# # Two transformer layers with LRU, pooling, attention and gated feed-forward

A Trainium2 kernel in Tile, and a series of changes to it. Each change is traced through the code, then its result is given.

The kernel walks one plan of weight chunks, modulation rows (`ada`) and kept weights in order; `fill` prefetches them by DMA, ScalarE makes the high part of each chunk outside `WHOLE` and VectorE or GpSimd the low part. `queue` holds the halves back, so up to three wait in `halves` before `consume` hands the oldest to its `s_...` routine, whose matmuls accumulate in eight PSUM banks. Each `consume` raises `self.now` by one and first issues the work that `later` registered for that step, such as evacuations and the pool and LRU stages. Bank use follows the `busy` set, the three side banks, or direct indices in `start_work`, `s_mix`, `s_out1` and `s_ffa`. Overlapping accesses are ordered by generated semaphores (two TensorE accesses to one tile by queue order only) according to the order in which the code issues them.

## The inputs

The reference program's inputs, by name, type and shape:

~~~text
x: float32 [1, 256, 2048]
c: float32 [1, 2048]
w_ada: float32 [1, 2048, 12288]
b_ada: float32 [1, 12288]
g_norm_mix: float32 [1, 2048]
w_in: float32 [1, 2048, 3072]
w_conv: float32 [1, 4, 1024]
b_conv: float32 [1, 1024]
w_rg_a: float32 [1, 16, 64, 64]
b_rg_a: float32 [1, 1024]
w_rg_i: float32 [1, 16, 64, 64]
b_rg_i: float32 [1, 1024]
lru_lambda: float32 [1, 1024]
w_pool: float32 [1, 4, 256, 256]
ls_pool: float32 [1, 4, 256]
w_out: float32 [1, 2048, 2048]
g_norm_ffn: float32 [1, 2048]
w_ffn_gate: float32 [1, 2048, 5632]
w_ffn_up: float32 [1, 2048, 5632]
w_ffn_down: float32 [1, 5632, 2048]
g_norm_final: float32 [2048]
attn_norm_w_2: float32 [1, 2048]
w_in_2: float32 [1, 2048, 11264]
ret_norm_w_2: float32 [1, 1024]
w_ret_up_2: float32 [1, 1024, 2048]
w_moba_up_2: float32 [1, 1024, 2048]
w_out_2: float32 [1, 2048, 2048]
ffn_norm_w_2: float32 [1, 2048]
w_ffn_up_2: float32 [1, 2048, 11264]
conv_w_2: float32 [1, 3, 11264]
conv_b_2: float32 [1, 11264]
w_ffn_down_2: float32 [1, 5632, 2048]
final_norm_w_2: float32 [2048]
~~~

## The kernel

This version passes the check below. Parts that the changes do not touch are left out, as marked.

~~~python
import math
from collections import deque
from contextlib import ExitStack
import numpy as np
import concourse.bass as bass
import concourse.tile as tile
from concourse import mybir
from concourse._compat import with_exitstack
P = 128
T = 256
D = 2048
KT = D // P
F = mybir.dt.float32
R = mybir.dt.float32r
AF = mybir.ActivationFunctionType
OP = mybir.AluOpType
EPS = 1e-6
NH = 44
PARTS = ((0, 24), (24, 44))
SETS = PARTS[0][1] // 4
LRU_START = 8
GROUPS = ((0,), (1,), (2, 3), (4, 5), (6, 7))
AHEAD = 3
POOL_ORDER = (3, 2, 1, 0)
POOL_SHARE = {"gr": 2, "out1": 2, "ffa": 2, "down1": 4, "gate1": 4, "up1": 4}
WHOLE = {"mix"}
ADA_GR = (0, 0, 1, 0, 1, 1, 1, 1)
ADA_OUT = (1, 1, 1, 1, 1, 1, 1, 1, 1, 1, 1, 1, 0, 1, 1, 1)
ADA_FF = (1, 1, 1, 0) * 9 + (0,) * 12
POOL_WINDOWS = (2, 4, 8, 16)
SH1, SC1, GT1, SH2, SC2, GT2 = range(6)
VEC = {}
def _vec_layout():
    n = 0
    for name, cols in (("b_ada", 96), ("g_norm_mix", 16), ("g_norm_ffn", 16), ("g_norm_final", 16),
                       ("attn_norm_w_2", 16), ("ffn_norm_w_2", 16), ("final_norm_w_2", 16),
                       ("w_conv", 32), ("b_conv", 8), ("b_rg_a", 8), ("b_rg_i", 8),
                       ("lru_lambda", 8), ("ls_pool", 8), ("ret_norm_w_2", 8),
                       ("conv_w_2", 264), ("conv_b_2", 88)):
        VEC[name] = (n, cols)
        n += cols
    return n
NVEC = _vec_layout()
def col_chunk(w, m, kts=range(KT)):
    return [(w, k, m) for k in kts]
def down_tiles(w, h0, h1):
    first = [(w, k, m) for ks in (range(h0, h1 - 4), range(h1 - 4, h1)) for m in range(4) for k in ks]
    return first + [(w, k, m) for m in range(4, 16) for k in range(h0, h1)]
def make_plan():
    plan = []
    w = plan.append
    ada = deque([GT1 * 16 + k for k in range(16)])
    for k in range(KT):
        ada.append(SC2 * 16 + k)
        ada.append(SH2 * 16 + k)
    ada.extend(GT2 * 16 + k for k in range(16))
    def some_ada(n=1, upto=None):
        while ada and (n > 0 or upto in ada):
            w(("ada", ada.popleft()))
            n -= 1
    for k in range(KT):
# ... lines 62 to 64 left out
            gates = (("keep", "gates", None, [("w_rg_a", t, 0) for t in range(8)] + [("w_rg_i", t, 0) for t in range(8)]))
        w(("w", "mix", k, [("w_in", k, m) for m in (*range(8), *range(16, 24))]))
    pools = (("keep", "pool", None, [("w_pool", 4 * g + 2 * c + d, 0) for g in range(4) for c in range(2) for d in range(2)]))
    for m in range(8):
        some_ada(ADA_GR[m])
        w(("w", "gr", m, col_chunk("w_in", 8 + m)))
        if m in (2, 4):
            plan.append(pools if m == 2 else gates)
    pool = [8 + 2 * g + c for g in POOL_ORDER for c in range(2)]
    flat = [("w_out", k, m) for ks in (pool, range(8)) for m in range(16) for k in ks]
    for c in range(16):
        some_ada(ADA_OUT[c], SH2 * 16 + 1 if c == 15 else None)
        w(("w", "out1", c, flat[16 * c:16 * c + 16]))
    chunks = []
    for group in GROUPS:
        chunks += [(p, s, group) for s in range(SETS) for p in group]
    for c, (p, s, group) in enumerate(chunks):
        ahead = max(q for q, _, _ in chunks[:c + 3])
        some_ada(ADA_FF[c], SH2 * 16 + 2 * ahead + 1)
        w(("w", "ffa", (p, s, group), [(n, k, 4 * s + j) for k in (2 * p, 2 * p + 1) for n in ("w_ffn_gate", "w_ffn_up")
                                       for j in range(4)]))
    for part, (h0, h1) in enumerate(PARTS):
        for j in range(h0, h1):
            if part == 0:
                break
            w(("w", "gate1", j, col_chunk("w_ffn_gate", j)))
            w(("w", "up1", j, col_chunk("w_ffn_up", j)))
        flat = down_tiles("w_ffn_down", h0, h1)
        for c in range(0, len(flat), 16):
            some_ada()
            w(("w", "down1", (part, c), flat[c:c + 16]))
    W = "w_in_2"
    for h in range(8):
# ... lines 98 to 121 left out
    for part, (h0, h1) in enumerate(PARTS):
# ... lines 123 to 125 left out
        flat = down_tiles("w_ffn_down_2", h0, h1)
        for c in range(0, len(flat), 16):
            w(("w", "down2", (part, c), flat[c:c + 16]))
    return plan
class Tiles:
    def __init__(self, kern, name, hl):
        self.kern, self.name, self.hl, self.units, self.done = kern, name, hl, {}, set()
        self.per = 2 if hl else 4
    def unit(self, i):
        if i not in self.units:
            shape, dt = ([P, 2, 2 * T], R) if self.hl else ([P, 4, T], F)
            self.units[i] = self.kern.unit(shape, dt, self.name)
        return self.units[i]
    def put(self, k, done=True):
        if done:
            self.done.add(k)
        return self.unit(k // self.per)[:, k % self.per]
    def __getitem__(self, k):
        while k not in self.done:
            self.kern.advance()
        return self.unit(k // self.per)[:, k % self.per]
    def pair(self, k, parts=P):
        self[k], self[k + 1]
        return self.unit(k // self.per)[:parts, k % self.per:k % self.per + 2]
class Kernel:
    def __init__(self, ctx, tc, ins, out):
        self.tc, self.nc, self.ins, self.out = tc, tc.nc, ins, out
        self.plan = make_plan()
        pool = lambda name, bufs, **k: ctx.enter_context(tc.tile_pool(name=name, bufs=bufs, **k))
        self.consts = pool("consts", 1)
        self.raws = pool("raws", 4)
        self.whs = pool("whs", 5)
        self.wls = pool("wls", 4)
        self.unit_pool = pool("units", 24)
        self.tmps = pool("tmps", 8)
        self.tmps2 = pool("tmps2", 4)
        self.tiny = pool("tiny", 12)
        self.accs = pool("accs", 2)
        psum = pool("psum", 1, space=bass.MemoryType.PSUM)
        ctx.enter_context(tc.manual_schedule())
        self.banks = [psum.tile([P, 512], F, name=f"bank{i}") for i in range(8)]
        self.main_i = self.side_i = 0
        self.pending = []
        self.side = deque()
        self.busy = set()
        self.now = self.order = 0
        self.ob, self.sg, self.mr = {}, {}, {}
        self.ffn_ready, self.waiting = False, []
        self.lru_done, self.raw_gel = False, []
    def unit(self, shape, dtype=F, name="unit"):
        return self.unit_pool.tile(shape, dtype, tag="unit", name=name)
    def tmp(self, n=T, name="tmp"):
        return (self.tmps if n <= T else self.tmps2).tile([P, n], F, tag="tmp", name=name)
    def hl(self, name):
        return Tiles(self, name, True)
    def f32(self, name):
        return Tiles(self, name, False)
    def tin(self, n, name="tin"):
        return self.tiny.tile([P, n], F, tag=f"tiny{n}", name=name)
    def main_bank(self):
        i = self.main_i % 5
        while i in self.busy:
            self.advance()
        self.busy.add(i)
        self.main_i += 1
        return self.banks[i]
    def free(self, *banks):
        self.busy -= {i for i, b in enumerate(self.banks) if any(b is c for c in banks)}
    def side_bank(self):
        b = self.banks[5 + self.side_i % 3]
        self.side_i += 1
        return b
    def v(self, name, i=None, n=1):
        o, c = VEC[name]
        if i is None:
            return self.vec[:, o:o + c]
        return self.vec[:, o + i:o + i + n]
    def mm(self, out, lhsT, rhs, start, stop):
        self.nc.tensor.matmul(out, lhsT, rhs, start=start, stop=stop, skip_group_check=True)
    def later(self, n, *stages, when=None):
        def run():
            if when is not None and not when():
                self.push(1, run)
                return
            stages[0]()
            if len(stages) > 1:
                self.later(1, *stages[1:])
        self.push(n, run)
    def push(self, n, fn):
        self.order += 1
        self.pending.append((self.now + n, self.order, fn))
    def advance(self, needed=True):
        assert self.pending or not needed
        self.now += 1
        self.run_due()
    def run_due(self):
        while True:
            due = sorted((p for p in self.pending if p[0] <= self.now), key=lambda p: p[:2])
            if not due:
# ... lines 225 to 228 left out
    def pump(self):
        if self.side:
            for f in self.side.popleft():
                f()
    def add_side(self, fns, start=0):
        for i, f in enumerate(fns):
            while len(self.side) <= start + i:
                self.side.append([])
            self.side[start + i].append(f)
    def fill(self):
        while self.next_load < len(self.plan):
            it = self.plan[self.next_load]
            if it[0] != "keep":
                kind = it[0] == "w" and it[1] in WHOLE
                if not self.room[kind]:
                    return
# ... lines 245 to 247 left out
    def load(self, n):
        it = self.plan[n]
        nc = self.nc
        if it[0] == "ada":
            t = self.raws.tile([P, D], F, tag="raw", name="raw")
            nc.sync.dma_start(t, self.ins["ada"][self.ada_n])
            self.ada_n += 1
        elif it[0] == "keep":
            t = [self.unit([P, 8, P], name=it[1]) for _ in range(2)]
            for i in range(2):
                nc.sync.dma_start(t[i].rearrange("p a b -> p (a b)"), self.ins["ws"][self.w_n][:, i * 1024:(i + 1) * 1024])
            self.w_n += 1
        elif it[1] in WHOLE:
            t = [p.tile([P, 8, P], F, tag=g, name="whole") for p, g in ((self.whs, "wh"), (self.wls, "wl"))]
# ... lines 262 to 264 left out
        else:
            t = self.raws.tile([P, D], F, tag="raw", name="raw")
# ... lines 267 to 269 left out
    def run(self):
# ... lines 271 to 276 left out
        for n, it in enumerate(self.plan):
            if it[0] == "ada":
                raw = self.loaded.pop(n)
                for i in range(2):
                    h = raw[:, i * 1024:(i + 1) * 1024]
                    self.nc.vector.scalar_tensor_tensor(h, h, 1.0, self.cact[i], op0=OP.mult, op1=OP.mult,
                                                        accum_out=self.mod2[:, i, it[1]:it[1] + 1])
                self.room[0] += 1
                self.fill()
                self.ada_done(it[1])
                if len(halves) > 2:
                    self.consume(*halves.popleft())
                else:
                    self.advance(False)
            elif it[0] == "keep":
                setattr(self, "w_" + it[1], self.loaded.pop(n))
            elif it[1] in WHOLE:
                for half, w in enumerate(self.loaded.pop(n)):
                    self.queue([it, half, w, None])
            else:
                raw = self.loaded.pop(n)
                for half in range(2):
                    wh = self.whs.tile([P, 8, P], R, tag="wh", name="wh")
                    src = raw[:, half * 1024:(half + 1) * 1024]
                    self.nc.scalar.copy(wh.rearrange("p a b -> p (a b)"), src)
                    self.queue([it, half, wh, src])
        self.low(halves[-1])
        while halves:
            self.consume(*halves.popleft())
        while self.pending:
            self.advance()
        self.finish()
    n_half = 0
    def queue(self, h):
        self.halves.append(h)
        if len(self.halves) > 1:
            self.low(self.halves[-2])
        if len(self.halves) > 3:
            self.consume(*self.halves.popleft())
    def low(self, h):
        it, half, wh, src = h
        if it[1] in WHOLE:
            return
        wl = self.wls.tile([P, 8, P], R, tag="wl", name="wl")
        self.n_half += 1
        pool = it[1] in POOL_SHARE and self.n_half % POOL_SHARE[it[1]] == 0
        (self.nc.gpsimd if pool else self.nc.vector).tensor_sub(wl.rearrange("p a b -> p (a b)"), src,
                                                                wh.rearrange("p a b -> p (a b)").bitcast(F))
        if half == 1:
            self.room[0] += 1
            self.fill()
        h[:] = [it, half, wh, wl]
    def consume(self, it, half, wh, wl):
        self.now += 1
        self.run_due()
        self.pump()
        getattr(self, "s_" + it[1])(it[2], half, wh, wl, it[3])
        if it[1] in WHOLE and half == 1:
            self.room[1] += 1
            self.fill()
    def prod2(self, bank, wh, wl, x, start, stop):
        self.mm(bank, wh, x, start, False)
        self.mm(bank[:, T:], wl, x[:, :T], False, stop)
    def prod1(self, acc, w, x, start, stop):
        self.mm(acc, w, x, start, stop)
    def prod3(self, acc, wh, wl, x, start, stop):
        self.mm(acc, wh, x[:, :T], start, False)
        self.mm(acc, wh, x[:, T:], False, False)
        self.mm(acc, wl, x[:, :T], False, stop)
    def col_group(self, X, half, wh, wl, tiles, three, *stages, when=None):
# ... lines 347 to 349 left out
        for s in range(8):
            k = tiles[half * 8 + s][1]
            first, last = half == 0 and s == 0, half == 1 and s == 7
            if wl is None:
                self.prod1(b[:, :T], wh[:, s], X(k), first, last)
            else:
                self.prod2(b, wh[:, s], wl[:, s], X(k), first, last)
        if half == 1:
            self.evac(b, three, *stages, when=when)
    def evac(self, b, three, *stages, when=None):
        if three:
            self.later(1, lambda: (stages[0](b), self.free(b)), *stages[1:], when=when)
        else:
            box = []
            def copy():
                box.append(self.tmp())
                self.nc.scalar.copy(box[0], b[:, T:])
            self.later(1, copy)
            self.later(2, lambda: (stages[0](b, box[0]), self.free(b)), *stages[1:], when=when)
    def split_stages(self, get, src, scale=None):
        nc = self.nc
        def hi():
            y = get(False)
            if scale is None:
                nc.scalar.copy(y[:, :T], src())
            else:
                nc.scalar.activation(y[:, :T], src(), AF.Copy, scale=scale)
        def lo():
            y = get(True)
            if scale is None:
                nc.vector.tensor_sub(y[:, T:], src(), y[:, :T].bitcast(F))
            else:
                nc.vector.scalar_tensor_tensor(y[:, T:], src(), scale, y[:, :T].bitcast(F), op0=OP.mult, op1=OP.subtract)
        return hi, lo
    def accumulate(self, acc, sq, m):
        if m == 0:
            self.nc.gpsimd.tensor_copy(acc, sq)
        elif m < KT - 1:
            self.nc.gpsimd.tensor_add(acc, acc, sq)
        if m == KT - 2:
            self.warm_sqrt()
    def new_acc(self):
        return self.accs.tile([P, T], F, tag="acc", name="acc")
    def token_sum(self, b, sq, start, stop):
        for j in range(2):
            self.mm(b[:, j:j + 1], sq[:, j * P:(j + 1) * P], self.ones[:, 0:1], start and j == 0, stop)
    def token_sums(self, acc, last):
        b = self.side_bank()
        self.token_sum(b, acc, True, False)
        self.token_sum(b, last, False, True)
        return b[:, 0:2]
# ... lines 401 to 403 left out
        def one():
            nc.vector.tensor_scalar(a, src(), scale, EPS, op0=OP.mult, op1=OP.add)
            nc.scalar.activation(s, a, AF.Sqrt)
# ... lines 407 to 414 left out
    def spread_stages(self, cols, out):
        nc = self.nc
        st = {}
        def diag():
            st["d"] = [self.tmp(P, name="diag") for _ in range(2)]
            for j in range(2):
                nc.vector.tensor_scalar(st["d"][j], self.ident, cols[:, j:j + 1], None, op0=OP.mult)
        def product():
            st["b"] = self.side_bank()
            for j in range(2):
                self.mm(st["b"][:, j * P:(j + 1) * P], self.ones, st["d"][j], j == 0, True)
        def copy():
            nc.scalar.copy(out, st["b"][:, :T])
        return diag, product, copy
    def norm_factor(self, n, acc, last):
        self.rb_ready = False
        st = {}
        y = self.tin(2, "vy")
        def sums():
            st["s"] = self.token_sums(acc, last)
        def ready():
            self.rb_ready = True
        one, two = self.rsqrt_stages(lambda: st["s"], 1.0 / D, y)
        diag, product, copy = self.spread_stages(y, self.rb)
        self.later(n, sums, one, lambda: (two(), diag()), product, lambda: (copy(), ready()))
    def warm_sqrt(self):
        self.nc.scalar.activation(self.tin(2, "warm"), self.ones[:, :2], AF.Sqrt)
    def has_rb(self):
        return self.rb_ready
    def started(self):
        nc, ins, cs = self.nc, self.ins, self.consts
        self.vec = cs.tile([P, NVEC], F, name="vec")
        self.mod2 = cs.tile([P, 2, 96], F, name="mod2")
        self.mod = cs.tile([P, 96], F, name="mod")
        self.ones = cs.tile([P, P], F, name="ones")
        self.ident = cs.tile([P, P], F, name="ident")
        self.rb = cs.tile([P, T], F, name="rb")
        self.x = cs.tile([P, KT, T], F, name="x")
# ... lines 453 to 461 left out
    def start_work(self):
# ... lines 463 to 467 left out
        for i in range(4):
            x = self.x[:, 4 * i:4 * i + 4]
            if i % 2:
                nc.vector.tensor_mul(sq[i], x, x)
            else:
                nc.scalar.activation(sq[i], x, AF.Square)
            if i:
# ... lines 475 to 480 left out
        self.b1 = cs.tile([P, 32], F, name="b1")
        self.gs = cs.tile([P, 16], F, name="gs")
        self.sh = cs.tile([P, 16], F, name="sh")
        self.gt = cs.tile([P, 16], F, name="gt")
        self.gw = cs.tile([P, 16], F, name="gw")
        self.hb = cs.tile([P, 16], F, name="hb")
        self.l4 = cs.tile([P, 16], F, name="l4")
# ... lines 488 to 490 left out
        def consts():
            nc.vector.tensor_mul(self.gw, self.v("g_norm_final"), self.v("attn_norm_w_2"))
            nc.vector.tensor_scalar(self.hb[:, :8], self.v("b_rg_a"), 0.5, None, op0=OP.mult)
            nc.vector.tensor_scalar(self.hb[:, 8:], self.v("b_rg_i"), 0.5, None, op0=OP.mult)
        self.later(14, consts, *self.log_sigmoid_stages())
    def log_sigmoid_stages(self):
        nc = self.nc
        lam = self.v("lru_lambda")
        neg, a, e, z, z2, s = (self.tin(8, n) for n in ("neg", "absl", "el", "zl", "z2l", "sl"))
        def one():
            nc.vector.tensor_scalar(neg, lam, -1.0, None, op0=OP.mult)
            nc.vector.tensor_tensor(a, lam, neg, op=OP.max)
            nc.scalar.activation(e, a, AF.Exp, scale=-1.0)
# ... lines 504 to 509 left out
        def terms(ns):
            for n in ns:
                nc.vector.tensor_mul(s, s, z2)
                nc.vector.tensor_scalar(s, s, 1.0 / n, None, op0=OP.add)
# ... lines 514 to 520 left out
    def ada_done(self, i):
        nc = self.nc
        mod, k = divmod(i, 16)
        if mod in (SH1, SH2):
            both = self.mod.rearrange("p (a b) -> p a b", a=6)
            both2 = self.mod2.rearrange("p i (a b) -> p i a b", a=6)
            c = slice(mod, mod + 2)
            nc.vector.tensor_add(both[:, c, k], both2[:, 0, c, k], both2[:, 1, c, k])
            sc = SC1 if mod == SH1 else SC2
            o = 0 if mod == SH1 else 16
            g = self.v("g_norm_mix" if mod == SH1 else "g_norm_ffn", k)
            nc.vector.scalar_tensor_tensor(self.gs[:, k:k + 1], self.mod[:, sc * 16 + k:sc * 16 + k + 1],
                                           self.b1[:, o + k:o + k + 1], g, op0=OP.add, op1=OP.mult)
            nc.vector.tensor_add(self.sh[:, k:k + 1], self.mod[:, i:i + 1], self.v("b_ada", i))
            if mod == SH1 or self.ffn_ready:
                self.modulated(k)
            else:
                self.waiting.append(k)
        else:
            nc.vector.tensor_add(self.gt[:, k:k + 1], self.mod2[:, 0, i:i + 1], self.mod2[:, 1, i:i + 1])
            nc.vector.tensor_add(self.gt[:, k:k + 1], self.gt[:, k:k + 1], self.v("b_ada", i))
    def modulated(self, k, fast=False):
        nc = self.nc
        e = nc.vector if fast else nc.gpsimd
        t = self.tmp()
        gs, sh = self.gs[:, k:k + 1], self.sh[:, k:k + 1]
        if not self.ffn_ready:
            self.Xf[k] = t
            e.tensor_mul(t, self.x[:, k], self.rb)
            nc.vector.tensor_scalar(t, t, gs, sh, op0=OP.mult, op1=OP.add)
            y = self.X.put(k)
            nc.scalar.copy(y[:, :T], t)
            e.tensor_sub(y[:, T:], t, y[:, :T].bitcast(F))
            return
        y = self.X.put(k, fast)
        def one():
            e.tensor_mul(t, self.x[:, k], self.rb)
        def two():
            nc.scalar.activation(y[:, :T], t, AF.Identity, scale=gs, bias=sh)
            e.tensor_scalar(t, t, gs, sh, op0=OP.mult, op1=OP.add)
        def three():
            e.tensor_sub(y[:, T:], t, y[:, :T].bitcast(F))
            self.X.done.add(k)
        if fast:
            one(), two(), three()
        else:
            self.later(0, one, two, three)
    def s_mix(self, k, half, wh, wl, tiles):
        nc = self.nc
        for s in range(8):
            self.prod1(self.banks[s][:, half * T:(half + 1) * T], wh[:, s], self.Xf[k], k == 0 and half == 0, k == KT - 1)
        if half == 1:
            self.Xf.pop(k)
        if k == KT - 1 and half == 1:
            self.main_i = 0
            self.xr, self.xp, self.gel, self.ys = self.f32("xr"), self.f32("xp"), self.f32("gel"), self.hl("ys")
            self.ly, self.la, self.lz = (self.f32(n) for n in ("ly", "la", "lz"))
            self.cnt = self.consts.tile([P, 4, 2, 16], F, name="cnt")
            nc.scalar.dma_start(self.cnt, self.ins["cnt"])
            def out():
                for t in range(8):
                    nc.vector.tensor_copy(self.xr.put(t), self.banks[t][:, :T])
                    nc.scalar.copy(self.xp.put(t), self.banks[t][:, T:])
                for i, g in enumerate(POOL_ORDER):
                    self.later(2 * i, *self.pool_stages(g))
            out()
            for t in range(8):
                self.later(LRU_START + t * 3 // 2, *self.lru_stages(t))
    def s_gr(self, t, half, wh, wl, tiles):
        def evac(b):
            if self.lru_done:
                self.nc.scalar.activation(self.gel.put(t), b[:, :T], AF.Gelu_apprx_tanh)
            else:
                self.nc.scalar.copy(self.gel.put(t, False), b[:, :T])
                self.raw_gel.append(t)
        if half == 0:
            self.cur = self.main_bank()
        for s in range(8):
            k = tiles[half * 8 + s][1]
            self.prod3(self.cur[:, :T], wh[:, s], wl[:, s], self.X[k], k == 0, k == KT - 1)
        if half == 1:
            self.evac(self.cur, True, evac)
    def pool_stages(self, g):
        nc = self.nc
        st = {}
        x = self.xp.pair(2 * g)
        def windows():
            win = self.unit([P, 2, 2, T], name="win")
            st["w"] = self.windows(g, (x, win))
        def minus():
            src, st["p"] = st["w"]
            nc.vector.scalar_tensor_tensor(st["p"], src, 1.0 / POOL_WINDOWS[g], x, op0=OP.mult, op1=OP.subtract)
        def product():
            b = st["b"] = self.main_bank()
            for d in range(2):
                for c in range(2):
                    self.mm(b[:, d * T:(d + 1) * T], self.w_pool[g // 2][:, 4 * (g % 2) + 2 * c + d], st["p"][:, c],
                            d == 0 and c == 0, c == 1)
        def split(d):
            i = 2 * g + d
            return self.split_stages(lambda f: self.ys.put(8 + i, f), lambda: st["b"][:, d * T:(d + 1) * T],
                                     self.v("ls_pool", i))
        def both(i):
            for d in range(2):
                split(d)[i]()
            if i:
                self.free(st["b"])
        return windows, lambda: None, minus, product, lambda: both(0), lambda: both(1)
    def windows(self, g, win):
        nc = self.nc
        src = win[0]
        bufs = [win[1][:, 0], win[1][:, 1]]
        d = 1
        i = 0
        w = POOL_WINDOWS[g]
        while d < w:
            o = bufs[i % 2]
            nc.gpsimd.tensor_add(o[:, :, d:], src[:, :, d:], src[:, :, :T - d])
            nc.gpsimd.tensor_copy(o[:, :, :d], src[:, :, :d])
            src = o
            d *= 2
            i += 1
        nc.gpsimd.tensor_mul(src[:, :, :16], src[:, :, :16], self.cnt[:, g])
        return src, bufs[i % 2]
    def lru_stages(self, t):
        nc = self.nc
        st = {}
        def conv():
            y, x = self.ly.put(t), self.xr[t]
            cw = lambda j: self.v("w_conv", j * 8 + t)
            for j, s in ((2, 1), (1, 2), (0, 3)):
                nc.vector.scalar_tensor_tensor(y[:, s:], x[:, :T - s], cw(j), y[:, s:], op0=OP.mult, op1=OP.add)
            st["y"] = y
        def conv0():
            nc.scalar.activation(self.ly.put(t), self.xr[t], AF.Identity, scale=self.v("w_conv", 24 + t),
                                 bias=self.v("b_conv", t))
        def product():
            b = st["g"] = self.side_bank()
            self.mm(b[:, :T], self.w_gates[0][:, t], st["y"], True, True)
            self.mm(b[:, T:], self.w_gates[1][:, t], st["y"], False, True)
        def acts():
            b = st["g"]
            tr, ti, t2 = self.tmp(), self.tmp(), self.tmp()
            nc.scalar.activation(tr, b[:, :T], AF.Tanh, scale=0.5, bias=self.hb[:, t:t + 1])
            nc.scalar.activation(ti, b[:, T:], AF.Tanh, scale=0.5, bias=self.hb[:, 8 + t:9 + t])
            lp, ln = self.l4[:, t:t + 1], self.l4[:, 8 + t:9 + t]
            a = self.la.put(t)
            nc.scalar.activation(a, tr, AF.Exp, scale=lp, bias=lp)
            nc.scalar.activation(t2, tr, AF.Tanh, scale=ln, bias=ln)
            nc.scalar.activation(self.lz.put(t), a, AF.Square)
            st["ti"], st["t2"] = ti, t2
        def rest():
            z, y = self.lz[t], st["y"]
            nc.vector.scalar_tensor_tensor(z, z, 1.0, st["t2"], op0=OP.add, op1=OP.mult)
            nc.vector.scalar_tensor_tensor(y, st["ti"], 1.0, y, op0=OP.add, op1=OP.mult)
            if t == 7:
                self.lru_end()
        return conv0, conv, product, acts, rest
    def lru_end(self):
        nc = self.nc
        def sqrt():
            for q in range(2):
                z = self.lz.unit(q)
                nc.scalar.activation(z, z, AF.Sqrt, scale=0.25)
        def mul(t):
            nc.gpsimd.tensor_mul(self.ly[t], self.ly[t], self.lz[t])
        def scan(t):
            u, z = self.ly[t], self.lz[t]
            nc.vector.tensor_tensor_scan(z, self.la[t], u, 0.0, op0=OP.mult, op1=OP.add)
        def gelu():
            for t in self.raw_gel:
                g = self.gel.put(t)
                nc.scalar.activation(g, g, AF.Gelu_apprx_tanh)
            self.lru_done = True
        def gated(t):
            z = self.lz[t]
            nc.gpsimd.tensor_mul(z, self.gel[t], z)
            self.later(1, *self.split_stages(lambda d: self.ys.put(t, d), lambda: z))
        pairs = lambda f: tuple(lambda q=q: (f(2 * q), f(2 * q + 1)) for q in range(4))
        self.later(1, sqrt, gelu)
        self.later(2, *pairs(mul))
        self.later(3, *pairs(scan))
        for q in range(4):
            self.later(4 + q, pairs(gated)[q], when=lambda q=q: {2 * q, 2 * q + 1} <= self.gel.done)
    def s_out1(self, c, half, wh, wl, tiles):
        nc = self.nc
        if c == 0 and half == 0:
            self.acc = self.new_acc()
        def evac(m, b):
            x = self.x[:, m]
            def add():
                nc.vector.scalar_tensor_tensor(x, b, self.gt[:, m:m + 1], x, op0=OP.mult, op1=OP.add)
            def square():
                sq = self.tmp()
                nc.scalar.activation(sq, x, AF.Square)
                self.accumulate(self.acc, sq, m)
                if m == 15:
                    self.norm_factor(1, self.acc, sq)
            self.later(1, add, square)
        m = 2 * (c % 8) + half
        b = self.banks[c % 8][:, half * T:(half + 1) * T]
        for s in range(8):
            k = tiles[half * 8 + s][1]
            self.prod3(b, wh[:, s], wl[:, s], self.ys[k], c < 8 and half == 0 and s == 0, c >= 8 and s == 7)
        if c >= 8 and half == 1:
            for i in range(2):
                evac(m - 1 + i, self.banks[c % 8][:, i * T:(i + 1) * T])
        if c == 15 and half == 1:
            while self.pending:
                self.advance()
            self.X = self.hl("X")
            self.ffn_ready = True
            for i, k in enumerate(self.waiting):
                self.modulated(k, i < 2)
    def s_ffa(self, info, half, wh, wl, tiles):
        p, st, group = info
        nc = self.nc
        if p == 0 and st == 0 and half == 0:
            self.part, self.hid = {}, self.hl("hid")
        banks = self.banks[4 * (st % 2):4 * (st % 2) + 4]
        first, last = p == group[0] and half == 0, p == group[-1] and half == 1
        for s in range(8):
            _, k, j = tiles[half * 8 + s]
            self.prod3(banks[s % 4][:, (s // 4) * T:(s // 4 + 1) * T], wh[:, s], wl[:, s], self.X[k], first and s < 4, last)
        if not last:
            return
        for i in range(4):
            j, b = 4 * st + i, banks[i]
            if group is GROUPS[0]:
                def spill(j=j, b=b):
                    if j % 2 == 0:
                        u = self.unit([P, 2, 2 * T], name="part")
                        self.part[j], self.part[j + 1] = u[:, 0], u[:, 1]
                    nc.scalar.copy(self.part[j], b)
                self.later(1 + i // 2, spill)
                continue
            def add(j=j, b=b):
                nc.vector.tensor_add(self.part[j], b, self.part[j])
            if group is not GROUPS[-1]:
                self.later(1 + i // 2, add)
                continue
            def silu(j=j):
                t = self.part[j][:, :T]
                nc.scalar.activation(t, t, AF.Silu)
            def mul(j=j):
                t = self.part[j][:, :T]
                nc.vector.tensor_mul(t, t, self.part[j][:, T:])
            hid = self.hid
            self.later(1 + i // 2, add, silu, mul, *self.split_stages(lambda d, j=j: hid.put(j, d),
                                                                      lambda j=j: self.part[j][:, :T]))
        self.main_i = 0
    def hid_stages(self, j, src):
        hid = self.hid
        return self.split_stages(lambda d: hid.put(j % PARTS[1][0], d), src)
    def s_gate1(self, j, half, wh, wl, tiles):
        if half == 0 and j == PARTS[1][0]:
            self.hid = self.hl("hid")
        st = {}
        def add(b, t):
            self.nc.vector.tensor_add(t, b[:, :T], t)
            st["t"] = t
        def silu():
            self.nc.scalar.activation(st["t"], st["t"], AF.Silu)
            self.sg[j] = st["t"]
# ... lines 785 to 787 left out
        def add(b, t):
            self.nc.vector.tensor_add(t, b[:, :T], t)
            self.nc.vector.tensor_mul(t, t, self.sg.pop(j))
            st["t"] = t
# ... lines 792 to 802 left out
    def s_down1(self, info, half, wh, wl, tiles):
        nc = self.nc
        part = info[0]
        def evac(m, b):
            x = self.x[:, m]
            g = self.gt[:, m:m + 1]
            def add():
                nc.vector.scalar_tensor_tensor(x, b[:, :T], g, x, op0=OP.mult, op1=OP.add)
                nc.vector.scalar_tensor_tensor(x, b[:, T:], g, x, op0=OP.mult, op1=OP.add)
                self.free(b)
            if part == 0:
                self.later(1, add)
                return
            if m == 0:
                self.accA, self.accB = self.new_acc(), self.new_acc()
                self.X = self.hl("X")
            X = self.X
            hi, lo = self.split_stages(lambda d: X.put(m, d), lambda: x, self.gw[:, m:m + 1])
            def squares():
                hi()
                self.last_sq = []
                for acc, sc in ((self.accA, 1.0), (self.accB, self.v("g_norm_final", m))):
                    sq = self.tmp()
                    self.last_sq.append(sq)
                    nc.scalar.activation(sq, x, AF.Square, scale=sc)
                    self.accumulate(acc, sq, m)
            self.later(1, add, squares, lo)
            if m == 15:
                self.load_consts2()
                self.between(4)
        self.down(half, wh, wl, tiles, part, evac)
    def load_consts2(self):
# ... lines 835 to 838 left out
        self.mask2 = self.consts.tile([P, T], F, name="mask2")
# ... lines 840 to 843 left out
    def between(self, n):
# ... lines 845 to 848 left out
        self.rc = self.consts.tile([P, 2], F, name="rc")
        self.ra = self.consts.tile([P, T], F, name="ra")
        def sums():
            st["a"], st["b"] = (self.token_sums(a, q) for a, q in zip((self.accA, self.accB), self.last_sq))
        a1, a2 = self.rsqrt_stages(lambda: st["a"], 1.0 / D, ya)
        b1, b2 = self.rsqrt_stages(lambda: sb, 1.0 / D, yb)
        def mid():
            a2()
            nc.vector.tensor_mul(sb, st["b"], ya)
            nc.vector.tensor_mul(sb, sb, ya)
            b1()
        def both():
            b2()
            nc.vector.tensor_mul(self.rc, ya, yb)
            dc()
            da()
# ... lines 865 to 872 left out
        def final(k):
            x = self.x[:, k]
            nc.vector.scalar_tensor_tensor(x, x, self.v("g_norm_final", k), self.ra, op0=OP.mult, op1=OP.mult)
        self.later(n, sums, a1, mid, both, lambda: (pc(), pa()), end,
                   lambda: self.add_side([lambda k=k: final(k) for k in range(KT)]))
    def moba_qk(self, name, h, half, wh, wl, tiles):
        nc = self.nc
        if h == 0 and half == 0:
            setattr(self, name, self.f32(name))
        q = getattr(self, name)
        def evac(b, t):
            nc.vector.tensor_add(t, b[:, :T], t)
            nc.vector.tensor_mul(q.put(h), t, self.rb)
            if h % 2:
                self.later(1, *self.moba_rotary(q, h - 1))
        self.col_group(lambda k: self.X[k], half, wh, wl, tiles, False, evac, when=self.has_rb)
    def s_mq(self, *a):
        self.moba_qk("mq", *a)
    def s_mk(self, *a):
        self.moba_qk("mk", *a)
# ... lines 893 to 904 left out
    def tok_major(self, name, info, half, wh, wl, tiles):
        nc = self.nc
        nb, k0 = info
        if half == 0 and k0 == 0:
            self.vb = [self.main_bank(), self.main_bank()]
            if nb == 0:
                setattr(self, name, [self.unit([P, 1024], name=name) for _ in range(2)])
        for kk in range(2):
# ... lines 913 to 915 left out
            for j in range(2):
# ... lines 917 to 919 left out
                self.mm(self.vb[j], xl, w4h, False, k == KT - 1)
        if half == 1 and k0 == KT - 4:
            t = getattr(self, name)
            vb = self.vb
            def evac():
                for j in range(2):
                    nc.scalar.activation(t[j][:, 512 * nb:512 * nb + 512], vb[j], AF.Copy, scale=self.rc[:, j:j + 1])
                self.free(*vb)
                if nb == 1 and name == "mv":
                    for h in range(8):
                        self.moba_head(h)
                if nb == 1 and name == "rv":
                    self.rv_ready = True
            self.later(1, evac)
    rv_ready = False
    def s_mv(self, *a):
        self.tok_major("mv", *a)
    def s_rv(self, *a):
        self.tok_major("rv", *a)
# ... lines 939 to 966 left out
        def turn():
            b = st["t"] = self.side_bank()
            for i in range(3):
                nc.tensor.transpose(b[:, i * P:(i + 1) * P], st["p"][:, i * P:(i + 1) * P], self.ident)
        def copy():
            st["pt"] = self.tmp(2 * T, name="pt")
            nc.scalar.copy(st["pt"][:, :3 * P], st["t"][:, :3 * P])
# ... lines 974 to 987 left out
        def evac(b, tt):
            nc.vector.tensor_add(q.put(t), b[:, :T], tt)
# ... lines 990 to 997 left out
                def rest():
                    nc.vector.tensor_sub(x1, x1, s1)
                    nc.vector.tensor_add(x2, x2, s2)
                self.later(1, rest)
        self.col_group(lambda k: self.X[k], half, wh, wl, tiles, False, evac, rotary)
    def s_rq(self, *a):
        self.ret_qk("rq", *a)
    def s_rk(self, *a):
        self.ret_qk("rk", *a)
# ... lines 1007 to 1011 left out
        def evac(b, tt):
            nc.vector.tensor_add(tt, b[:, :T], tt)
            nc.vector.tensor_mul(tt, tt, self.rb)
            st["t"] = tt
        def silu():
            nc.scalar.activation(self.rg.put(t), st["t"], AF.Silu)
            if t % 2:
                self.ret_head(t // 2)
# ... lines 1020 to 1075 left out
        def evac(b, t):
            self.nc.vector.tensor_add(t, b[:, :T], t)
            self.nc.vector.tensor_mul(t, t, self.rb)
            st["t"] = t
        def tanh():
            self.nc.scalar.activation(g.put(m % 4), st["t"], AF.Tanh, scale=0.5)
        self.col_group(lambda k: self.X[k], half, wh, wl, tiles, False, evac, tanh)
    def s_gret(self, *a):
        self.gate2("gret", *a)
    def s_gmoba(self, *a):
        self.gate2("gmoba", *a)
# ... lines 1087 to 1099 left out
        def one(b, t):
            nc.vector.tensor_add(t, b[:, :T], t)
            nc.vector.scalar_tensor_tensor(t, self.gret[m % 4], 1.0, t, op0=OP.add, op1=OP.mult)
            self.mr[m] = t
# ... lines 1104 to 1112 left out
    def drain_side(self):
        while self.side:
            self.pump()
            self.now += 1
            self.run_due()
# ... lines 1118 to 1124 left out
        def add(b):
            nc.vector.tensor_add(x, b[:, :T], x)
            nc.vector.tensor_add(x, b[:, T:], x)
# ... lines 1128 to 1158 left out
        def conv(b, t):
            st["y"] = self.conv2(b, t, j)
        def silu():
            self.nc.scalar.activation(st["y"], st["y"], AF.Silu)
            self.sg[j] = st["y"]
# ... lines 1164 to 1166 left out
        def conv(b, t):
            st["y"] = y = self.conv2(b, t, NH + j)
            self.nc.vector.tensor_mul(y, y, self.sg.pop(j))
# ... lines 1170 to 1174 left out
        def evac(m, b):
            x = self.x[:, m]
            def add():
                nc.vector.tensor_add(x, b[:, :T], x)
                nc.vector.tensor_add(x, b[:, T:], x)
                self.free(b)
            def square():
                if m == 0:
                    self.acc = self.new_acc()
                sq = self.tmp()
                nc.scalar.activation(sq, x, AF.Square)
                self.accumulate(self.acc, sq, m)
                nc.scalar.activation(x, x, AF.Copy, scale=self.v("final_norm_w_2", m))
                if m == 15:
                    self.norm_factor(1, self.acc, sq)
            self.later(1, add, *((square,) if part else ()))
# ... lines 1191 to 1200 left out
def build(ctx: ExitStack, tc, ins, out):
    Kernel(ctx, tc, ins, out).run()
# ... lines 1203 to 1259 left out
def kernel(**inputs):
# ... lines 1261 to 1264 left out
    ins = {n: nc.dram_tensor(n, v.shape, mybir.dt.from_np(v.dtype), kind="ExternalInput").ap() for n, v in arrays.items()}
    out = nc.dram_tensor("out_0_dram", (P, KT, T), F, kind="ExternalOutput").ap()
# ... lines 1267 to 1272 left out
~~~

## The check

Each version is built for the chip and then run in the instruction-level simulator with its race detector on. The run must end, and the outputs must be finite and agree with the reference within bounds. A version can fail by a data race (a PSUM bank conflict among them), a semaphore race, a deadlock, NaN or inf, wrong values, a read of memory that it has not written, or a refusal by the build. The simulator fills memory that was never written with NaN and refuses most reads of bytes that still belong to an earlier tile. Tile gives a tile its slot at its first write; tiles of one tag take their slots in the order in which the code first writes them, while other ready work may be reordered; a deadlock over slots is found when the kernel is built.

## Change 1, to the kernel above

~~~diff
--- before.py
+++ after.py
@@ -19,13 +19,14 @@
 PARTS = ((0, 24), (24, 44))
 SETS = PARTS[0][1] // 4
 LRU_START = 8
-GROUPS = ((0,), (1,), (2, 3), (4, 5), (6, 7))
+POOL_STEP = 3
+GROUPS = ((0, 1), (2, 3), (4, 5, 6, 7))
 AHEAD = 3
 POOL_ORDER = (3, 2, 1, 0)
-POOL_SHARE = {"gr": 2, "out1": 2, "ffa": 2, "down1": 4, "gate1": 4, "up1": 4}
+POOL_SHARE = {"gr": "DDP", "out1": "PD", "ffa": "PD", "gate1": "DDDP", "up1": "DDDP", "down1": "DDDP"}
 WHOLE = {"mix"}
-ADA_GR = (0, 0, 1, 0, 1, 1, 1, 1)
-ADA_OUT = (1, 1, 1, 1, 1, 1, 1, 1, 1, 1, 1, 1, 0, 1, 1, 1)
+ADA_GR = (0, 0, 1, 1, 1, 1, 1, 1)
+ADA_OUT = (1,) * 16
 ADA_FF = (1, 1, 1, 0) * 9 + (0,) * 12
 POOL_WINDOWS = (2, 4, 8, 16)
 SH1, SC1, GT1, SH2, SC2, GT2 = range(6)
@@ -77,7 +78,7 @@
         w(("w", "out1", c, flat[16 * c:16 * c + 16]))
     chunks = []
     for group in GROUPS:
-        chunks += [(p, s, group) for s in range(SETS) for p in group]
+        chunks += [(p, s, group) for p in group for s in range(2)] + [(p, s, group) for s in range(2, SETS) for p in group]
     for c, (p, s, group) in enumerate(chunks):
         ahead = max(q for q, _, _ in chunks[:c + 3])
         some_ada(ADA_FF[c], SH2 * 16 + 2 * ahead + 1)
@@ -171,7 +172,7 @@
         self.now = self.order = 0
         self.ob, self.sg, self.mr = {}, {}, {}
         self.ffn_ready, self.waiting = False, []
-        self.lru_done, self.raw_gel = False, []
+        self.lru_done, self.raw_gel, self.acts = False, [], 0
     def unit(self, shape, dtype=F, name="unit"):
         return self.unit_pool.tile(shape, dtype, tag="unit", name=name)
     def tmp(self, n=T, name="tmp"):
@@ -319,7 +320,8 @@
             return
         wl = self.wls.tile([P, 8, P], R, tag="wl", name="wl")
         self.n_half += 1
-        pool = it[1] in POOL_SHARE and self.n_half % POOL_SHARE[it[1]] == 0
+        share = POOL_SHARE.get(it[1], "D")
+        pool = share[self.n_half % len(share)] == "P"
         (self.nc.gpsimd if pool else self.nc.vector).tensor_sub(wl.rearrange("p a b -> p (a b)"), src,
                                                                 wh.rearrange("p a b -> p (a b)").bitcast(F))
         if half == 1:
@@ -582,7 +584,7 @@
                     nc.vector.tensor_copy(self.xr.put(t), self.banks[t][:, :T])
                     nc.scalar.copy(self.xp.put(t), self.banks[t][:, T:])
                 for i, g in enumerate(POOL_ORDER):
-                    self.later(2 * i, *self.pool_stages(g))
+                    self.later(POOL_STEP * i, *self.pool_stages(g))
             out()
             for t in range(8):
                 self.later(LRU_START + t * 3 // 2, *self.lru_stages(t))
@@ -625,7 +627,7 @@
                 split(d)[i]()
             if i:
                 self.free(st["b"])
-        return windows, lambda: None, minus, product, lambda: both(0), lambda: both(1)
+        return windows, lambda: None, lambda: None, minus, product, lambda: both(0), lambda: both(1)
     def windows(self, g, win):
         nc = self.nc
         src = win[0]
@@ -669,6 +671,7 @@
             nc.scalar.activation(t2, tr, AF.Tanh, scale=ln, bias=ln)
             nc.scalar.activation(self.lz.put(t), a, AF.Square)
             st["ti"], st["t2"] = ti, t2
+            self.acts += 1
         def rest():
             z, y = self.lz[t], st["y"]
             nc.vector.scalar_tensor_tensor(z, z, 1.0, st["t2"], op0=OP.add, op1=OP.mult)
@@ -706,6 +709,10 @@
         nc = self.nc
         if c == 0 and half == 0:
             self.acc = self.new_acc()
+            for k in range(8, 16):
+                self.ys[k]
+        while c == 5 and self.acts < 8:
+            self.advance()
         def evac(m, b):
             x = self.x[:, m]
             def add():
~~~

The change regroups and reorders the first FFN's chunks, shifts the `ada` loads, recasts `POOL_SHARE` as engine patterns, spaces out `pool_stages` and adds waits in `s_out1`. Two things are to be checked: whether every bank `s_out1` writes has had its pool and LRU readers issued beforehand, and whether `gt[:, m:m + 1]` holds the `GT1` value when each `add` of `s_out1` reads it.

Let N be `self.now` when the last `mix` half is consumed. Each `consume` adds one, so the 16 `gr` halves fall at N+1 to N+16 or later, and the first `out1` half at N+17. The last `pool_stages` begins at N+9 and its seventh stage, `both(1)`, runs at N+15. `acts` for t=7 runs at N+18+3 = N+21, while bank 5 is first written by chunk 5, at N+27. The added waits agree with this, so the bank readers are issued first.

`ADA_GR` now sums to 6 and `ADA_OUT` adds one per chunk. The 17th deque entry, `SC2 * 16`, therefore stands before `out1` chunk 10. Every chunk leaves three halves waiting, here (8,1), (9,0), (9,1).

For that entry `run` calls `self.ada_done(it[1])` before `self.consume(*halves.popleft())`. `mod` is 4 and k is 0, so `else` writes the scale over `GT1` in `gt[:, 0:1]`. Only then is (8,1) consumed, which registers `add` for m=0. That `add` multiplies the mixer output by the scale of `SC2`, and block 0 of `x` becomes wrong.

Verdict: it gives wrong values.

Result: the version gave wrong values.

~~~text
output 0 (1, 256, 2048): relative error 6.080e-01 (under 2e-2 is asked for); farthest at (0, 235, 87): -2.4887735843658447 for 2.070575714111328
~~~

## Change 2, to the kernel above

~~~diff
--- before.py
+++ after.py
@@ -19,13 +19,14 @@
 PARTS = ((0, 24), (24, 44))
 SETS = PARTS[0][1] // 4
 LRU_START = 8
-GROUPS = ((0,), (1,), (2, 3), (4, 5), (6, 7))
+POOL_STEP = 3
+GROUPS = ((0, 1), (2, 3), (4, 5, 6, 7))
 AHEAD = 3
 POOL_ORDER = (3, 2, 1, 0)
-POOL_SHARE = {"gr": 2, "out1": 2, "ffa": 2, "down1": 4, "gate1": 4, "up1": 4}
+POOL_SHARE = {"gr": "DDP", "out1": "PD", "ffa": "PD", "gate1": "DDDP", "up1": "DDDP", "down1": "DDDP"}
 WHOLE = {"mix"}
-ADA_GR = (0, 0, 1, 0, 1, 1, 1, 1)
-ADA_OUT = (1, 1, 1, 1, 1, 1, 1, 1, 1, 1, 1, 1, 0, 1, 1, 1)
+ADA_GR = (0, 0, 1, 1, 1, 1, 1, 1)
+ADA_OUT = (1,) * 16
 ADA_FF = (1, 1, 1, 0) * 9 + (0,) * 12
 POOL_WINDOWS = (2, 4, 8, 16)
 SH1, SC1, GT1, SH2, SC2, GT2 = range(6)
@@ -77,7 +78,7 @@
         w(("w", "out1", c, flat[16 * c:16 * c + 16]))
     chunks = []
     for group in GROUPS:
-        chunks += [(p, s, group) for s in range(SETS) for p in group]
+        chunks += [(p, s, group) for p in group for s in range(2)] + [(p, s, group) for s in range(2, SETS) for p in group]
     for c, (p, s, group) in enumerate(chunks):
         ahead = max(q for q, _, _ in chunks[:c + 3])
         some_ada(ADA_FF[c], SH2 * 16 + 2 * ahead + 1)
@@ -171,7 +172,7 @@
         self.now = self.order = 0
         self.ob, self.sg, self.mr = {}, {}, {}
         self.ffn_ready, self.waiting = False, []
-        self.lru_done, self.raw_gel = False, []
+        self.lru_done, self.raw_gel, self.acts = False, [], 0
     def unit(self, shape, dtype=F, name="unit"):
         return self.unit_pool.tile(shape, dtype, tag="unit", name=name)
     def tmp(self, n=T, name="tmp"):
@@ -319,7 +320,8 @@
             return
         wl = self.wls.tile([P, 8, P], R, tag="wl", name="wl")
         self.n_half += 1
-        pool = it[1] in POOL_SHARE and self.n_half % POOL_SHARE[it[1]] == 0
+        share = POOL_SHARE.get(it[1], "D")
+        pool = share[self.n_half % len(share)] == "P"
         (self.nc.gpsimd if pool else self.nc.vector).tensor_sub(wl.rearrange("p a b -> p (a b)"), src,
                                                                 wh.rearrange("p a b -> p (a b)").bitcast(F))
         if half == 1:
@@ -536,7 +538,7 @@
                 self.modulated(k)
             else:
                 self.waiting.append(k)
-        else:
+        elif mod in (GT1, GT2):
             nc.vector.tensor_add(self.gt[:, k:k + 1], self.mod2[:, 0, i:i + 1], self.mod2[:, 1, i:i + 1])
             nc.vector.tensor_add(self.gt[:, k:k + 1], self.gt[:, k:k + 1], self.v("b_ada", i))
     def modulated(self, k, fast=False):
@@ -582,7 +584,7 @@
                     nc.vector.tensor_copy(self.xr.put(t), self.banks[t][:, :T])
                     nc.scalar.copy(self.xp.put(t), self.banks[t][:, T:])
                 for i, g in enumerate(POOL_ORDER):
-                    self.later(2 * i, *self.pool_stages(g))
+                    self.later(POOL_STEP * i, *self.pool_stages(g))
             out()
             for t in range(8):
                 self.later(LRU_START + t * 3 // 2, *self.lru_stages(t))
@@ -625,7 +627,7 @@
                 split(d)[i]()
             if i:
                 self.free(st["b"])
-        return windows, lambda: None, minus, product, lambda: both(0), lambda: both(1)
+        return windows, lambda: None, lambda: None, minus, product, lambda: both(0), lambda: both(1)
     def windows(self, g, win):
         nc = self.nc
         src = win[0]
@@ -669,6 +671,7 @@
             nc.scalar.activation(t2, tr, AF.Tanh, scale=ln, bias=ln)
             nc.scalar.activation(self.lz.put(t), a, AF.Square)
             st["ti"], st["t2"] = ti, t2
+            self.acts += 1
         def rest():
             z, y = self.lz[t], st["y"]
             nc.vector.scalar_tensor_tensor(z, z, 1.0, st["t2"], op0=OP.add, op1=OP.mult)
@@ -706,6 +709,10 @@
         nc = self.nc
         if c == 0 and half == 0:
             self.acc = self.new_acc()
+            for k in range(8, 16):
+                self.ys[k]
+        while c == 5 and self.acts < 8:
+            self.advance()
         def evac(m, b):
             x = self.x[:, m]
             def add():
~~~

The change regroups FFN chunks, shifts `ada` loads, recasts `POOL_SHARE`, spaces out `pool_stages`, adds waits in `s_out1` and limits the `gt` writes in `ada_done` to `GT1` and `GT2`. Two things are to be checked: whether `gt` holds `GT1` values for every `add` of `s_out1`, and whether each set's banks in `s_ffa` are evacuated before a later set's first matmul writes them.

`elif mod in (GT1, GT2)` admits mod 2 and 5; an `SC2` entry, mod 4, writes nothing, and its column is summed by the `SH2` branch through `slice(mod, mod + 2)`. `GT1` fills deque entries 1 to 16: six before `gr` chunks, ten before `out1` chunks 0 to 9. The earliest `add` comes from half 1 of chunk 8, consumed at the entry before chunk 10. `GT2` starts at entry 49. The last `out1` half drains `self.pending` at the second `ffa` chunk, when 25 entries have been taken. Every `add` thus reads `GT1`.

`s_ffa` gives even sets banks 0 to 3 and odd sets banks 4 to 7. A finished set registers its four evacuations at one and two steps. In group (0, 1), set 0 ends at chunk 2 and set 2 starts at chunk 4; the two halves of chunk 3 supply both steps. Set 5 ends at chunk 11, and set 1 of the next group starts at chunk 13. In the last group set 0 ends at chunk 30 and set 2 starts at chunk 32. Each `consume` runs `run_due` before its matmuls, so every evacuation is issued first.

Verdict: it passes the check.

Result: the version passed the check.

## Change 3, on top of change 2

~~~diff
--- before.py
+++ after.py
@@ -172,7 +172,7 @@
         self.now = self.order = 0
         self.ob, self.sg, self.mr = {}, {}, {}
         self.ffn_ready, self.waiting = False, []
-        self.lru_done, self.raw_gel, self.acts = False, [], 0
+        self.lru_done, self.raw_gel = False, []
     def unit(self, shape, dtype=F, name="unit"):
         return self.unit_pool.tile(shape, dtype, tag="unit", name=name)
     def tmp(self, n=T, name="tmp"):
@@ -671,7 +671,6 @@
             nc.scalar.activation(t2, tr, AF.Tanh, scale=ln, bias=ln)
             nc.scalar.activation(self.lz.put(t), a, AF.Square)
             st["ti"], st["t2"] = ti, t2
-            self.acts += 1
         def rest():
             z, y = self.lz[t], st["y"]
             nc.vector.scalar_tensor_tensor(z, z, 1.0, st["t2"], op0=OP.add, op1=OP.mult)
@@ -709,10 +708,6 @@
         nc = self.nc
         if c == 0 and half == 0:
             self.acc = self.new_acc()
-            for k in range(8, 16):
-                self.ys[k]
-        while c == 5 and self.acts < 8:
-            self.advance()
         def evac(m, b):
             x = self.x[:, m]
             def add():
~~~

The change removes the `acts` counter and the two waits in `s_out1`, on `ys` tiles 8 to 15 and on the eight `acts` stages. Two things are to be checked: whether each `acts` stage has read its side bank before `s_out1` writes banks 5 to 7, and whether the pool products and their splits are finished with the main banks before `s_out1` writes those.

`lru_stages(t)` starts at `LRU_START + t * 3 // 2` steps after N, the value of `self.now` at the last `mix` half. For t=7 that is N+18, with `product` at N+20 and `acts` at N+21. `consume` adds one per half, and 16 `gr` halves precede `out1`, so chunk c, half h is consumed no earlier than N+17+2c+h. Bank 5 is first written by chunk 5, at N+27, and banks 6 and 7 later. All eight `acts` are issued before that without a counter.

The four `pool_stages` start at `POOL_STEP * i`, the last at N+9. Its stages are `windows` N+9, two empty ones, `minus` N+12, `product` N+13, `both(0)` N+14 and `both(1)` N+15, which frees the bank. The first `out1` half runs at N+17, and its `run_due` issues the evacuation of the last `gr` chunk before any matmul. The eight `self.ys[k]` that this half reads are in `done` since N+15, and `__getitem__` would advance until they were. No pool or `gr` reader of banks 0 to 4 is left to issue.

Verdict: it passes the check.

Result: the version passed the check.

## Change 4, to the kernel above

~~~diff
--- before.py
+++ after.py
@@ -77,7 +77,7 @@
         w(("w", "out1", c, flat[16 * c:16 * c + 16]))
     chunks = []
     for group in GROUPS:
-        chunks += [(p, s, group) for s in range(SETS) for p in group]
+        chunks += [(p, s, group) for p in group for s in range(2)] + [(p, s, group) for s in range(2, SETS) for p in group]
     for c, (p, s, group) in enumerate(chunks):
         ahead = max(q for q, _, _ in chunks[:c + 3])
         some_ada(ADA_FF[c], SH2 * 16 + 2 * ahead + 1)
@@ -171,7 +171,7 @@
         self.now = self.order = 0
         self.ob, self.sg, self.mr = {}, {}, {}
         self.ffn_ready, self.waiting = False, []
-        self.lru_done, self.raw_gel = False, []
+        self.lru_done, self.raw_gel, self.acts = False, [], 0
     def unit(self, shape, dtype=F, name="unit"):
         return self.unit_pool.tile(shape, dtype, tag="unit", name=name)
     def tmp(self, n=T, name="tmp"):
~~~

The change reorders each group's `ffa` chunks so that sets 0 and 1 run through all of the group's `p` before the other sets, and initialises an `acts` counter. Two things are to be checked: whether two sets accumulating at once in `s_ffa` keep to separate banks until evacuated, and whether `some_ada` supplies the modulation for each `X[k]` before the chunk that reads it.

`GROUPS` has two one-member groups, whose order stays the same. Group (2, 3) occupies chunks 12 to 23 and now begins (2,0), (2,1), (3,0), (3,1). `s_ffa` picks `self.banks[4 * (st % 2):4 * (st % 2) + 4]`, so set 0 accumulates in banks 0 to 3 and set 1 in banks 4 to 7. Set 0 ends at chunk 14; its evacuations are due one and two steps later, which are the two halves of chunk 15, and set 2 reuses the banks at chunk 16. Set 1 ends at 15 and set 3 starts at 18. Set 5 ends at 23 and the next set 1 starts at 25. The open sets never share a bank, and each bank is read before its next `start`.

A chunk with p reads `X[2 * p]` and `X[2 * p + 1]`. At chunk c, `some_ada` empties the deque through `SH2 * 16 + 2 * ahead + 1`, with `ahead` taken over `chunks[:c + 3]`. Chunk 14 is the first with p=3, so chunk 12 already demands `SH2` 7. For p=5 and 7 the first chunks are 26 and 38, covered at 24 and 36. `__getitem__` then advances until the split is done.

Verdict: it passes the check.

Result: the version passed the check.

## Change 5, on top of change 3

~~~diff
--- before.py
+++ after.py
@@ -538,7 +538,7 @@
                 self.modulated(k)
             else:
                 self.waiting.append(k)
-        elif mod in (GT1, GT2):
+        else:
             nc.vector.tensor_add(self.gt[:, k:k + 1], self.mod2[:, 0, i:i + 1], self.mod2[:, 1, i:i + 1])
             nc.vector.tensor_add(self.gt[:, k:k + 1], self.gt[:, k:k + 1], self.v("b_ada", i))
     def modulated(self, k, fast=False):
@@ -627,7 +627,7 @@
                 split(d)[i]()
             if i:
                 self.free(st["b"])
-        return windows, lambda: None, lambda: None, minus, product, lambda: both(0), lambda: both(1)
+        return windows, lambda: None, minus, product, lambda: both(0), lambda: both(1)
     def windows(self, g, win):
         nc = self.nc
         src = win[0]
~~~

The change restores the plain `else` in `ada_done`, so `SC1` and `SC2` entries also write `gt`, and removes one empty stage from `pool_stages`. Two things are to be checked: whether each `add` of `s_out1` reads its `gt` column while it holds the `GT1` value, and whether `minus` reads `win` only after the gpsimd work of `windows` on it is complete.

`ada` begins with 16 `GT1` entries, and entry 17 is `SC2 * 16`. `ADA_GR` sums to 6 and `ADA_OUT` takes one per chunk, so entries 7 to 16 stand before `out1` chunks 0 to 9 and entry 17 before chunk 10. After chunk 9 is queued, three halves wait: (8,1), (9,0), (9,1). `run` handles entry 17 by calling `ada_done` first and consuming a half afterwards.

In `ada_done`, `divmod` yields mod 4 and k 0. The restored `else` sums `mod2` and `b_ada` for that scale into `gt[:, 0:1]`. Then (8,1) is consumed and registers `add` for m=0, issued one step later. `GT1` of block 0 is gone by then, so `add` scales the mixer output of that block by the `SC2` value. Column 1 is safe, because its `SC2` entry comes before chunk 12.

`windows` writes `win` on GpSimd and `minus` reads it on VectorE. The removed stage only shortened the issue distance; the semaphore generated for the shared tile still holds `minus`. The last `both(1)` moves to N+14, N being the step of the last `mix` half, before `out1` at N+17. The wrong gate remains.

Verdict: it gives wrong values.

Result: the version gave wrong values.

~~~text
output 0 (1, 256, 2048): relative error 6.080e-01 (under 2e-2 is asked for); farthest at (0, 235, 87): -2.488774538040161 for 2.070573091506958
~~~
